# Two-layer transformer trunk with pooling mixer, differential attention and gated feed-forward

A Trainium2 kernel in Tile, and a series of changes to it. Each change is traced through the code, then its result is given.

The kernel keeps the 256-token residual stream in `x_tok` and runs a windowed pooling mixer, a gated feed-forward, differential attention over eight heads and a second feed-forward with the final norm. Most weights stream through `raw` tiles (three slots), are split into a high and a low float32r half in `whi` and `wlo`, and meet the transposed activations on PE, some pairs in a seven-product block scheme with sums in `tsum`, `thi` and `tlo`. Eight PSUM banks `b0` to `b7`, one slot each, hold the products and the transposes, and ScalarE and VectorE evacuate them. Tile tracks the accesses of every tile and sets all semaphores, while pools with `reuse_waits="tile"` take over the bytes of closed ones. At the end `in_order_of_need` models the trace as steps, simulates an order in `walk`, and chains the instructions of PE, DVE, ACT and SP, each in that order, with NoSync edges.

## The inputs

The reference program's inputs, by name, type and shape:

~~~text
x: float32 [1, 256, 2048]
norm_mix: float32 [2, 2048]
norm_ffn: float32 [2, 2048]
pool_w: float32 [1, 4, 512, 512]
pool_scale: float32 [1, 2048]
w_qkv: float32 [1, 2048, 6144]
lambda_q1: float32 [1, 128]
lambda_k1: float32 [1, 128]
lambda_q2: float32 [1, 128]
lambda_k2: float32 [1, 128]
subln_g: float32 [1, 256]
w_o: float32 [1, 2048, 2048]
w_gate: float32 [2, 2048, 5632]
w_up: float32 [2, 2048, 5632]
w_down: float32 [2, 5632, 2048]
final_norm: float32 [2048]
~~~

## The kernel

This version passes the check below.

~~~python
import heapq
import math
from contextlib import ExitStack
import concourse.bass as bass
import concourse.tile as tile
from concourse import mybir
from concourse.masks import make_identity
from concourse._compat import with_exitstack
F32 = mybir.dt.float32
F32R = mybir.dt.float32r
AF = mybir.ActivationFunctionType
ALU = mybir.AluOpType
AX = mybir.AxisListType
PSUM = bass.MemoryType.PSUM
P = 128
S = 256
D = 2048
NK = D // P
NP = NK // 2
DFF = 5632
NG = DFF // 512
H = 8
E = 256
EPS = 1e-6
WARM = 8
LATER = 70
ROUNDS = 3
WINDOWS = (2, 4, 8, 16)
BAND = 3 * P
PLAIN = 2
LAMBDA_INIT = 0.8 - 0.6 * math.exp(-0.3)
QK_SCALE = 128.0 ** -0.5
MASKED = 1.0e30
CHUNKS = (4, 4, 3)
SEVEN = (2, 4, 6)
SEVEN_DOWN = (2, 4, 6)
SEVEN_QKV = (2, 4, 6)
EARLY = (tuple(range(NP)), (4, 6))
LATE = ((0, 1, 3, 5, 4, 2, 6, 7), SEVEN_QKV)
SEVEN_O = (4, 6)
B12, B11, B22, B21 = range(4)
A22, A21, A11, A12, S1, S3, S2, S4 = range(8)
T1, T3, T2, T4 = range(4)
PE, DVE, ACT, SP, POOL = (mybir.EngineType.PE, mybir.EngineType.DVE, mybir.EngineType.Activation,
                          mybir.EngineType.SP, mybir.EngineType.Pool)
SIGNAL = 36
LANDING = 2100
PER_MIB = 2500
class Step:
    def __init__(self, k, ins=None):
        self.k, self.ins, self.engine = k, ins, ins.engine if ins else POOL
        self.dma = bool(ins) and ins.opcode == "DMACopy"
        self.before, self.after = set(), []
        if not ins:
            self.holds = self.lasts = 0
            return
        size = lambda ap: math.prod(c for _, c in list(ap.ap)[1:])
        n = max(size(a) for a in list(ins.outs) + list(ins.ins) if hasattr(a, "ap"))
        if self.dma:
            bytes_ = 4 * math.prod(c for _, c in ins.outs[0].ap)
            self.share = PER_MIB * bytes_ / 2 ** 20
            self.holds, self.lasts = (60 if self.engine == ACT else 330), LANDING + self.share
        elif self.engine == PE:
            n = size(ins.outs[0])
            one = 110 if ins.is_transpose else 14 + n / 2.4 if "float32r" in str(ins.ins[0].dtype) else 14 + n / 0.6
            self.holds, self.lasts = one, one + (0 if ins.is_transpose else 60)
        elif self.engine == DVE:
            if ins.opcode == "TensorScalarPtr":
                self.lasts = 185 + n / 0.96 if n > 8 else 159
            else:
                self.lasts = 152 + n / (1.92 if ins.opcode == "TensorCopy" else 0.96)
            self.holds = max(self.lasts - 80, 60)
        elif self.engine == ACT:
            self.lasts = 165 + n * 0.852
            if ins.opcode == "Activation" and any(hasattr(a, "ap") for a in list(ins.ins)[1:]):
                self.lasts += 100
            self.holds = max(self.lasts - 30, 60)
            if len(ins.outs) > 1:
                self.lasts, self.holds = self.lasts + 190, self.lasts + 160
        else:
            self.holds = self.lasts = 400
def steps_of(instructions):
    steps, seen, slots, users, gates = [], {}, {}, {}, {}
    open_, closed, pool_of = [], None, {}
    for ins in instructions:
        if ins.opcode == "TilePoolBoundary":
            if ins.op == "release":
                past = Step(len(steps))
                past.before = {k for n in seen if pool_of.get(n) == open_[-1] for k in users[n]}
                past.before |= {closed} if closed is not None else set()
                closed = past.k
                steps.append(past)
                open_.pop()
                continue
            open_.append(len(pool_of))
            pool_of.update((t.name, open_[-1]) for t in ins.bass_pool_tiles or ())
            continue
        if not any(hasattr(a, "bass_ap") for a in ins.outs):
            continue
        step = Step(len(steps), ins)
        for writes, args in ((False, ins.ins), (True, ins.outs)):
            for a in args:
                ap = getattr(a, "bass_ap", None)
                if ap is None or not hasattr(ap.tensor, "tag"):
                    continue
                t, dims = ap.tensor, [tuple(d) for d in ap.ap]
                first = ap.offset % dims[0][0]
                last = first + sum((c - 1) * s for s, c in dims[1:])
                alone = writes
                if t.space == PSUM:
                    first, last, alone = 0, 511, True
                if t.name not in seen:
                    seen[t.name], users[t.name], gate = [], [], set()
                    line = slots.setdefault(t.tag, [])
                    bufs = t.bufs or t.tag_meta.bufs
                    if len(line) >= bufs:
                        gate.update(users[line[-bufs]])
                    elif t.name in pool_of and closed is not None:
                        gate.add(closed)
                    if line:
                        gate.add(users[line[-1]][0])
                    line.append(t.name)
                    gates[t.name] = gate
                own = {k for f, l, w, k in seen[t.name] if (w or alone) and f <= last and first <= l}
                step.before |= own or gates[t.name]
                if alone:
                    seen[t.name] = [s for s in seen[t.name] if s[0] < first or s[1] > last or s[3] == step.k]
                seen[t.name].append((first, last, alone, step.k))
                users[t.name].append(step.k)
        step.before.discard(step.k)
        steps.append(step)
    for s in steps:
        for k in s.before:
            steps[k].after.append(s.k)
    return steps
def walk(steps, rank):
    missing = [len(s.before) for s in steps]
    ready, start = [0.0] * len(steps), [0.0] * len(steps)
    engines = (PE, DVE, ACT, SP, POOL)
    free, wire = {e: 0.0 for e in engines}, 0.0
    able, coming = {e: [] for e in engines}, {e: [] for e in engines}
    for s in steps:
        if not s.before:
            heapq.heappush(coming[s.engine], (0.0, s.k))
    for _ in steps:
        now, e = min((free[e] if able[e] else max(free[e], coming[e][0][0]), i)
                     for i, e in enumerate(engines) if able[e] or coming[e])
        e = engines[e]
        while coming[e] and coming[e][0][0] <= now:
            k = heapq.heappop(coming[e])[1]
            heapq.heappush(able[e], (rank[k], k))
        s = steps[heapq.heappop(able[e])[1]]
        start[s.k], free[e] = now, now + s.holds
        end = now + s.lasts
        if s.dma:
            begin = max(now + s.holds, wire)
            wire = begin + s.share
            end = begin + s.lasts
        for k in s.after:
            same = steps[k].engine == e and not s.dma
            ready[k] = max(ready[k], now + s.holds if same else end + SIGNAL)
            missing[k] -= 1
            if not missing[k]:
                heapq.heappush(coming[steps[k].engine], (ready[k], k))
    return start, max(free.values())
def due(steps, start):
    by_start = sorted(steps, key=lambda s: start[s.k])
    at, clock = {}, 0.0
    for s in by_start:
        if s.engine == PE:
            at[s.k], clock = clock, clock + s.holds
    limit = [0.0] * len(steps)
    for s in reversed(by_start):
        limit[s.k] = min([limit[k] - s.lasts - SIGNAL for k in s.after] + [at.get(s.k, clock)])
    return limit
def in_order_of_need(tc):
    steps = steps_of(list(tc.nc.cur_bb.bb.instructions))
    rank = [float(s.k) for s in steps]
    start, end = walk(steps, rank)
    for _ in range(ROUNDS):
        limit = due(steps, start)
        rank = [float(s.k) if s.engine in (PE, SP) else limit[s.k] for s in steps]
        again, span = walk(steps, rank)
        if span < end:
            start, end = again, span
    order = mybir.DependencyInfo(mybir.DependencyClass.NoSync, mybir.DependencyReason.DATA)
    for e in (PE, DVE, ACT, SP):
        line = sorted((s for s in steps if s.engine == e), key=lambda s: start[s.k])
        for one, two in zip(line, line[1:]):
            tc.add_manual_dep(two.ins, one.ins.name, order, reason="order of need")
    return start, end, steps
@with_exitstack
def trunk_kernel(ctx, tc, x_n, gains, scale_in, final_in, subln, lam_in, band, counts_in, dist,
                 pool_w, w_qk, w_v, w_o, w_gu, w_down, out):
    nc = tc.nc
    const = ctx.enter_context(tc.tile_pool(name="const", bufs=1))
    resid = ctx.enter_context(tc.tile_pool(name="resid", bufs=1))
    wraw = ctx.enter_context(tc.tile_pool(name="wraw", bufs=3))
    whl = ctx.enter_context(tc.tile_pool(name="whl", bufs=3))
    tmp = ctx.enter_context(tc.tile_pool(name="tmp", bufs=2))
    psum = ctx.enter_context(tc.tile_pool(name="psum", bufs=1, space=PSUM))
    turn = {"aux": 0, "of": 4}
    def bank(i, shape=(P, 512)):
        return psum.tile(list(shape), F32, name=f"b{i}", tag=f"b{i}")
    def aux(shape=(P, 512)):
        turn["aux"] += 1
        return bank(turn["aux"] % turn["of"], shape)
    gain_sb = const.tile([P, 6, NK], F32, name="gain_sb")
    dist_sb = const.tile([P, 2 * P], F32, name="dist_sb")
    ident = const.tile([P, P], F32, name="ident")
    ones = const.tile([P, P], F32, name="ones")
    nc.vector.memset(ones, 1.0)
    make_identity(nc, ident)
    x_tok = resid.tile([P, 4, 2, 512], F32, name="x_tok")
    def x_at(t, first, count=512):
        j, off = divmod(first, 512)
        return x_tok[:, j, t, off:off + count]
    def pair_shape(seven):
        return [P, 2, 8, P] if seven else [P, 2, 2, S]
    def operand(seven=()):
        return [resid.tile(pair_shape(p in seven), F32R, name="xp", tag=f"xp{p}") for p in range(NP)]
    def tile_of(xp, k):
        return xp[k // 2][:, k % 2]
    def f32(ap):
        return ap.bitcast(F32)
    def load(src):
        raw = wraw.tile([P, 4, 512], F32, name="raw")
        nc.sync.dma_start(out=raw, in_=src)
        return raw
    def halves(raw, lo_block=0):
        hi = whl.tile([P, 4, 512], F32R, name="whi")
        lo = whl.tile([P, 4, 512], F32R, name="wlo")
        nc.scalar.copy(hi[:, lo_block:], raw[:, lo_block:])
        nc.vector.tensor_tensor(lo[:, lo_block:], raw[:, lo_block:], f32(hi[:, lo_block:]), ALU.subtract)
        return hi, lo
    def sums(pool, raw):
        t = pool.tile([P, 4, 512], F32, name="tsum")
        nc.vector.tensor_tensor(t[:, T1:T3 + 1], raw[:, B11:B22 + 1],
                                raw[:, B12:B12 + 1].broadcast_to([P, 2, 512]), ALU.add)
        nc.vector.tensor_tensor(t[:, T2], t[:, T1], raw[:, B22], ALU.add)
        nc.vector.tensor_tensor(t[:, T4], t[:, T2], raw[:, B21], ALU.add)
        return t
    def sum_halves(pool, t, bufs):
        hi = pool.tile([P, 4, 512], F32R, name="thi", bufs=bufs)
        lo = pool.tile([P, 4, 512], F32R, name="tlo", bufs=bufs)
        nc.scalar.copy(hi, t)
        nc.vector.tensor_tensor(lo, t, f32(hi), ALU.subtract)
        return hi, lo
    M1, M6, M7, P5, P3, P4, M2, X = range(8)
    C11, C12, C21, C22 = M2, P3, P4, X
    def group(steps, pool, by_bank=0, bufs=1):
        plan = []
        for a, seven, src in steps:
            if seven:
                plan.append([(M1, [(A11, 0, B11)]), (M2, [(A12, 0, B21)]), (M6, [(S2, 1, T2)]), (M7, [(S3, 1, T3)]),
                             (P5, [(S1, 1, T1)]), (P3, [(S4, 0, B22)]), (P4, [(A22, 1, T4)])])
            else:
                plan.append([(C11, [((0, 0), 0, B11), ((1, 0), 0, B21)]), (C12, [((0, 0), 0, B12), ((1, 0), 0, B22)]),
                             (C21, [((0, 1), 0, B11), ((1, 1), 0, B21)]), (C22, [((0, 1), 0, B12), ((1, 1), 0, B22)])])
        left = {}
        for step in plan:
            for b, parts in step:
                left[b] = left.get(b, 0) + 3 * len(parts)
        ps = {}
        def prepared(seven, src):
            raw = load(src)
            t = sums(pool, raw) if seven else None
            w = [halves(raw, B11 if seven else 0)]
            if seven:
                w.append(sum_halves(pool, t, bufs))
            return w
        def products(a, seven, w, b, parts):
            first = b not in ps
            if first:
                ps[b] = bank(b)
            for at, which, block in parts:
                hi, lo = w[which]
                if seven:
                    ah, al = a[:, 0, at], a[:, 1, at]
                else:
                    k, t = at
                    if a.shape[2] == 8:
                        slot = ((A11, A21), (A12, A22))[k][t]
                        ah, al = a[:, 0, slot], a[:, 1, slot]
                    else:
                        ah, al = (a[:, k, i, t * P:(t + 1) * P] for i in range(2))
                for x, y in ((ah, hi), (ah, lo), (al, hi)):
                    left[b] -= 1
                    nc.tensor.matmul(ps[b], x, y[:, block], start=first, stop=(left[b] == 0))
                    first = False
        head = len(steps) - by_bank
        for (a, seven, src), step in zip(steps[:head], plan[:head]):
            w = prepared(seven, src)
            for b, parts in step:
                products(a, seven, w, b, parts)
        if by_bank:
            ws = [prepared(seven, src) for a, seven, src in steps[head:]]
            for n in range(len(plan[head])):
                for (a, seven, src), step, w in zip(steps[head:], plan[head:], ws):
                    products(a, seven, w, *step[n])
        return ps
    def combined(ps, pool):
        if M1 not in ps:
            return [[ps[C11], ps[C12]], [ps[C21], ps[C22]]]
        m1, u2, u3, p5 = (pool.tile([P, 512], F32, name=f"c{i}") for i in ("11", "12", "21", "22"))
        nc.scalar.copy(m1, ps[M1])
        nc.vector.tensor_tensor(u2, ps[M6], m1, ALU.add)
        nc.vector.tensor_tensor(m1, ps[M2], m1, ALU.add)
        nc.vector.tensor_tensor(u3, ps[M7], u2, ALU.add)
        nc.scalar.copy(p5, ps[P5])
        nc.vector.tensor_tensor(u2, p5, u2, ALU.subtract)
        nc.vector.tensor_tensor(p5, p5, u3, ALU.subtract)
        nc.vector.tensor_tensor(u2, ps[P3], u2, ALU.add)
        nc.vector.tensor_tensor(u3, ps[P4], u3, ALU.add)
        if X in ps:
            nc.vector.tensor_tensor(p5, ps[X], p5, ALU.add)
        return [[m1, u2], [u3, p5]]
    def rsqrt(ss, n, cols):
        v, s, t, r = (tmp.tile([P, 8], F32, name=f"rs_{x}") for x in "vstr")
        v, s, t, r = v[:, :cols], s[:, :cols], t[:, :cols], r[:, :cols]
        nc.vector.tensor_scalar(v, ss, 1.0 / n, EPS, ALU.mult, ALU.add)
        nc.scalar.activation(s, v, AF.Sqrt)
        nc.vector.reciprocal(s, s)
        nc.vector.tensor_tensor(t, s, s, ALU.mult)
        nc.vector.scalar_tensor_tensor(t, t, -0.5, v, ALU.mult, ALU.mult)
        nc.vector.scalar_tensor_tensor(r, t, 1.5, s, ALU.add, ALU.mult)
        return r
    def square_sum(ss, t, j):
        sq = tmp.tile([P, 512], F32, name="sq", bufs=1)
        nc.scalar.activation(sq, x_at(t, j * 512), AF.Square, accum_out=ss[:, t, j:j + 1])
    def row_scale(ss):
        tot = tmp.tile([P, 2], F32, name="ss_tot")
        nc.vector.tensor_reduce(tot, ss, AX.X, ALU.add)
        r = tmp.tile([P, 2], F32, name="r_tok", bufs=3)
        nc.vector.tensor_copy(r, rsqrt(tot, D, 2))
        return r
    def split(dst, src, gain):
        nc.scalar.activation(dst[:, 0, :], src, AF.Copy, scale=gain)
        nc.vector.scalar_tensor_tensor(dst[:, 1, :], src, gain, f32(dst[:, 0, :]), ALU.mult, ALU.subtract)
    def pair(dst, src, gains, seven):
        ps = aux((P, 2, 2, P))
        for i in range(2):
            for t in range(2):
                nc.tensor.transpose(ps[:, i, 1 - t if seven else t], src(i, t), ident)
        if not seven:
            if gains is None:
                both = ps.rearrange("p i t s -> p i (t s)")
                nc.scalar.copy(dst[:, :, 0], both)
                nc.vector.tensor_tensor(dst[:, :, 1], both, f32(dst[:, :, 0]), ALU.subtract)
            else:
                for i in range(2):
                    split(dst[:, i], ps[:, i].rearrange("p t s -> p (t s)"), gains[i])
            return
        e = tmp.tile([P, 8, P], F32, name="e", bufs=1)
        for i, at in ((0, slice(A21, A11 + 1)), (1, slice(A22, A12 + 1, A12 - A22))):
            nc.scalar.activation(e[:, at], ps[:, i], AF.Copy, scale=1.0 if gains is None else gains[i])
        nc.vector.tensor_tensor(e[:, S1:S3 + 1], e[:, A21:A11 + 1], e[:, A22:A21 + 1], ALU.subtract)
        nc.vector.tensor_tensor(e[:, S2], e[:, S1], e[:, A11], ALU.subtract)
        nc.vector.tensor_tensor(e[:, S4], e[:, A12], e[:, S2], ALU.add)
        nc.scalar.copy(dst[:, 0], e)
        nc.vector.tensor_tensor(dst[:, 1], e, f32(dst[:, 0]), ALU.subtract)
    def transposed(xp, j, gain, seven=()):
        for p in (2 * j, 2 * j + 1):
            pair(xp[p], lambda i, t: x_at(t, (2 * p + i) * P, P),
                 [gain_sb[:, gain, 2 * p + i:2 * p + i + 1] for i in range(2)], p in seven)
    xq = operand(SEVEN)
    ss = tmp.tile([P, 2, 4], F32, name="ss")
    with tc.tile_pool(name="start", bufs=1, reuse_waits="tile") as st:
        warm = tmp.tile([P, 8], F32, name="warm", bufs=1)
        nc.scalar.activation(warm[:, 0:1], ones[:, 0:1], AF.Sqrt)
        wp = aux()
        for _ in range(WARM):
            nc.tensor.matmul(wp[:, 0:P], ones, ones, start=True, stop=True)
        w_pool = [st.tile([P, 4, 512], F32, name=f"w{g}") for g in range(PLAIN)]
        scale_sb = st.tile([P, D], F32, name="scale_sb")
        band_raw = st.tile([P, 4, BAND], mybir.dt.bfloat16, name="band_raw")
        nc.scalar.dma_start(out=gain_sb, in_=gains)
        counts = st.tile([P, 8], F32, name="counts")
        ss_in = tmp.tile([P, 2, 4], F32, name="ss")
        def load_x(j):
            nc.sync.dma_start(out=x_tok[:, j], in_=x_n[j])
        def load_w(g, i):
            nc.sync.dma_start(out=w_pool[g][:, 2 * i:2 * i + 2], in_=pool_w[g, :, 2 * i:2 * i + 2])
        load_x(0)
        load_w(0, 0)
        load_x(1)
        load_w(0, 1)
        load_x(2)
        load_x(3)
        load_w(1, 0)
        load_w(1, 1)
        w_pool.append(load(pool_w[2]))
        nc.sync.dma_start(out=band_raw, in_=band)
        w_pool.append(load(pool_w[3]))
        nc.sync.dma_start(out=scale_sb, in_=scale_in)
        band_sb = st.tile([P, 4, BAND], F32R, name="band_sb")
        nc.scalar.dma_start(out=counts, in_=counts_in)
        counts = counts.rearrange("p (g t) -> p g t", t=2)
        xt, yp, y, zp, w_hl = {}, {}, {}, {}, {}
        whole = lambda g, at: g == 0 or g == 1 and at < 2
        def squares(j):
            for t in range(2):
                square_sum(ss_in, t, j)
        def turned(g):
            xt[g] = [st.tile([P, 2, S], F32, name="xt", bufs=3) if whole(g, 2 * i) else
                     st.tile([P, 2, 2, S], F32R, name="xt_hl", bufs=4) for i in range(2)]
            for i in range(2):
                ps = aux((P, 2, S))
                for k in range(2):
                    for t in range(2):
                        nc.tensor.transpose(ps[:, k, t * P:(t + 1) * P], x_at(t, (4 * g + 2 * i + k) * P, P), ident)
                for k in range(2):
                    at = 2 * i + k
                    gain = gain_sb[:, 0, 4 * g + at:4 * g + at + 1]
                    if whole(g, at):
                        nc.vector.tensor_scalar(xt[g][i][:, k], ps[:, k], gain, None, ALU.mult)
                    else:
                        split(xt[g][i][:, k], ps[:, k], gain)
        def halved(g, blocks):
            if g not in w_hl:
                w_hl[g] = [whl.tile([P, 4, 512], F32R, name=n) for n in ("whi", "wlo")]
            (hi, lo), raw = w_hl[g], w_pool[g]
            nc.scalar.copy(hi[:, blocks], raw[:, blocks])
            nc.vector.tensor_tensor(lo[:, blocks], raw[:, blocks], f32(hi[:, blocks]), ALU.subtract)
        def product(g, some):
            if some[0] == 0:
                yp[g] = [bank(4 + 2 * (g % 2) + t) for t in range(2)]
            for at in some:
                for t in range(2):
                    a, rows = xt[g][at // 2][:, at % 2], slice(t * P, (t + 1) * P)
                    if whole(g, at):
                        nc.tensor.matmul(yp[g][t], a[:, rows], w_pool[g][:, at], start=(at == 0), stop=(at == 3))
                        continue
                    hi, lo = w_hl[g]
                    for j, (u, v) in enumerate(((a[:, 0, rows], hi), (a[:, 0, rows], lo), (a[:, 1, rows], hi))):
                        nc.tensor.matmul(yp[g][t], u, v[:, at], start=(at == 0 and j == 0), stop=(at == 3 and j == 2))
        def scaled_halves(g):
            y[g] = [st.tile([P, 2, 512], F32R, name="y_hl", bufs=4) for _ in range(2)]
            for t in range(2):
                split(y[g][t], yp[g][t], r_in[:, t:t + 1])
        def means(g):
            zp[g] = [bank(2 + t) for t in range(2)]
            own = lambda t: band_sb[:, g, t * P:(t + 1) * P]
            for j in range(2):
                nc.tensor.matmul(zp[g][0], own(0), y[g][0][:, j], start=(j == 0), stop=(j == 1))
            for j in range(2):
                nc.tensor.matmul(zp[g][1], own(1), y[g][1][:, j], start=(j == 0), stop=False)
            for j in range(2):
                nc.tensor.matmul(zp[g][1], own(2), y[g][0][:, j], start=False, stop=(j == 1))
        def residual(g):
            cols = slice(g * 512, (g + 1) * 512)
            for t in range(2):
                z = st.tile([P, 512], F32, name="z", bufs=2)
                nc.vector.scalar_tensor_tensor(z, zp[g][t], counts[:, g, t:t + 1], scale_sb[:, cols], ALU.mult, ALU.mult)
                nc.vector.tensor_tensor(x_at(t, g * 512), z, x_at(t, g * 512), ALU.add)
                square_sum(ss, t, g)
        def onward(g):
            transposed(xq, g, 2, SEVEN)
        turned(0)
        product(0, (0,))
        turned(1)
        product(0, (1, 2, 3))
        for j in range(4):
            squares(j)
        r_in = row_scale(ss_in)
        halved(1, slice(2, 4))
        turned(2)
        turn["of"] = 2
        product(1, (0, 1))
        halved(2, slice(0, 2))
        scaled_halves(0)
        product(1, (2, 3))
        halved(2, slice(2, 4))
        nc.vector.tensor_copy(band_sb, band_raw)
        product(2, (0, 1))
        means(0)
        residual(0)
        halved(3, slice(0, 4))
        turned(3)
        product(2, (2, 3))
        scaled_halves(1)
        means(1)
        residual(1)
        onward(0)
        product(3, (0, 1, 2, 3))
        scaled_halves(2)
        means(2)
        onward(1)
        with tc.high_priority(-100):
            residual(2)
        scaled_halves(3)
        with tc.high_priority(-LATER):
            means(3)
            residual(3)
            onward(2)
            onward(3)
    turn["of"] = 4
    nc.sync.dma_start(out=dist_sb, in_=dist)
    def finish(cs, ys, final_sb, ss):
        for t in range(2):
            part = tmp.tile([P, 64], F32, name="part", bufs=2)
            nc.vector.tensor_reduce(part[:, 0:1], ss[:, t, 0:2], AX.X, ALU.add)
            for b in range(2):
                for h in range(2):
                    first = 1024 + b * 512 + h * S
                    mine = slice(h * S, (h + 1) * S)
                    nc.vector.tensor_tensor(x_at(t, first, S), cs[t][b][:, mine], x_at(t, first, S), ALU.add)
                    sq = tmp.tile([P, 512], F32, name="sq", bufs=1)
                    at = 1 + 2 * b + h
                    nc.scalar.activation(sq[:, :S], x_at(t, first, S), AF.Square, accum_out=part[:, at:at + 1])
                nc.vector.tensor_tensor(ys[1][:, t, b], x_at(t, 1024 + b * 512), final_sb[1][:, b * 512:(b + 1) * 512], ALU.mult)
            tot = tmp.tile([P, 2], F32, name="ss_tot")
            nc.vector.tensor_reduce(tot[:, 0:1], part[:, 0:5], AX.X, ALU.add)
            rt = rsqrt(tot[:, 0:1], D, 1)
            rows = slice(t * P, (t + 1) * P)
            nc.scalar.activation(ys[1][:, t, 0], ys[1][:, t, 0], AF.Copy, scale=rt)
            nc.scalar.dma_start(out=out[rows, 1024:1536], in_=ys[1][:, t, 0])
            for b in range(2):
                nc.vector.tensor_scalar(ys[0][:, t, b], ys[0][:, t, b], rt, None, ALU.mult)
            nc.sync.dma_start(out=out[rows, 0:1024], in_=ys[0][:, t].rearrange("p b n -> p (b n)"))
            nc.vector.tensor_scalar(ys[1][:, t, 1], ys[1][:, t, 1], rt, None, ALU.mult)
            nc.sync.dma_start(out=out[rows, 1536:2048], in_=ys[1][:, t, 1])
    def ffn(layer, xq, ss, next_op, next_gain):
        ss_next = tmp.tile([P, 2, 4], F32, name="ss")
        r = row_scale(ss)
        with tc.tile_pool(name=f"ffn{layer}", bufs=1, reuse_waits="tile") as hp:
            g0 = 0
            ys = []
            for c, n in enumerate(CHUNKS):
                last = c == len(CHUNKS) - 1
                hp_tiles = []
                if last and next_op is None:
                    final_sb = [hp.tile([P, 1024], F32, name="final_sb", tag=f"h{6 + i}") for i in range(2)]
                    for i in range(2):
                        nc.scalar.dma_start(out=final_sb[i], in_=final_in[:, i * 1024:(i + 1) * 1024])
                for g in range(g0, g0 + n):
                    by_seven = SEVEN if g else SEVEN[1:]
                    cs = combined(group([(xq[p], p in by_seven, w_gu[layer][g, p]) for p in range(NP)], hp), hp)
                    for t in range(2):
                        gate, up = cs[t]
                        nc.scalar.activation(gate, gate, AF.Silu, scale=r[:, t:t + 1])
                        nc.vector.scalar_tensor_tensor(up, up, r[:, t:t + 1], gate, ALU.mult, ALU.mult)
                    for i in range(2):
                        at = 2 * (g - g0) + i
                        ht = hp.tile(pair_shape(at in SEVEN_DOWN), F32R, name="h", tag=f"h{at}")
                        pair(ht, lambda k, t: cs[t][1][:, (2 * i + k) * P:(2 * i + k + 1) * P], None, at in SEVEN_DOWN)
                        hp_tiles.append(ht)
                for o in range(2):
                    if last and o == 1:
                        pre = tmp.tile([P, 8], F32, name="warm", bufs=1)
                        nc.scalar.activation(pre[:, 0:1], x_at(0, 0, 1), AF.Square)
                        nc.scalar.activation(pre[:, 0:1], pre[:, 0:1], AF.Sqrt)
                    ends = last and o and next_op is None
                    by_seven = () if ends else SEVEN_DOWN
                    cs = combined(group([(hp_tiles[i], i in by_seven, w_down[layer][o, 2 * g0 + i])
                                         for i in range(2 * n)], hp, 2 if ends else 0), hp)
                    if ends:
                        finish(cs, ys, final_sb, ss_next)
                        continue
                    for b, t in ((0, 0), (0, 1), (1, 0), (1, 1)):
                        j = 2 * o + b
                        nc.vector.tensor_tensor(x_at(t, j * 512), cs[t][b], x_at(t, j * 512), ALU.add)
                        if last:
                            square_sum(ss_next, t, j)
                        if last and next_op is None:
                            if b == 0 and t == 0:
                                ys.append([hp.tile([P, 2, 2, 512], F32, name="y", tag=("tsum", "thi")[i]) for i in range(2)])
                                ys = ys[0]
                            nc.vector.tensor_tensor(ys[o][:, t, b], x_at(t, j * 512),
                                                    final_sb[o][:, b * 512:(b + 1) * 512], ALU.mult)
                        if last and t and next_op is not None:
                            transposed(next_op, j, next_gain, SEVEN_QKV)
                g0 += n
        return ss_next
    xp = operand(SEVEN_QKV)
    ss = ffn(0, xq, ss, xp, 3)
    ss_next = tmp.tile([P, 2, 4], F32, name="ss")
    with tc.tile_pool(name="attn", bufs=1, reuse_waits="tile") as ap_, ExitStack() as heads:
        hq = heads.enter_context(tc.tile_pool(name="qk_sums", bufs=1, reuse_waits="tile"))
        at = heads.enter_context(tc.tile_pool(name="attn_tmp", bufs=2, reuse_waits="tile"))
        small = ap_.tile([P, 64], F32, name="small")
        qs_col, subln_sb, lam_sb, lp, le, neg_lam, gs = (
            small[:, a:b] for a, b in ((0, 2), (2, 4), (4, 8), (8, 10), (10, 12), (12, 13), (14, 16)))
        nc.sync.dma_start(out=subln_sb, in_=subln)
        nc.sync.dma_start(out=lam_sb, in_=lam_in)
        r_col = row_scale(ss)
        nc.vector.tensor_scalar(qs_col, r_col, QK_SCALE, None, ALU.mult)
        nc.vector.tensor_tensor(lp, lam_sb[:, 0:2], lam_sb[:, 2:4], ALU.mult)
        l_ps = aux()
        nc.tensor.matmul(l_ps[:, 0:2], ones, lp, start=True, stop=True)
        nc.scalar.activation(le, l_ps[:, 0:2], AF.Exp)
        nc.vector.scalar_tensor_tensor(neg_lam, le[:, 1:2], -LAMBDA_INIT, le[:, 0:1], ALU.add, ALU.subtract)
        nc.vector.tensor_scalar(gs, subln_sb, 1.0 - LAMBDA_INIT, None, ALU.mult)
        aT = []
        def scaled(cs, scales):
            for b, scale in enumerate(scales):
                for t in range(2):
                    nc.scalar.activation(cs[t][b], cs[t][b], AF.Copy, scale=scale[:, t:t + 1])
            return cs
        def transpose_probs(h, probs):
            a_t = ap_.tile([P, 3, P], F32, name=f"aT{h}")
            tr_ps = aux()
            for qb in range(2):
                for kb in range(qb + 1):
                    o0 = kb * S + qb * P
                    nc.tensor.transpose(tr_ps[:, o0:o0 + P], probs[qb][:, kb * P:(kb + 1) * P], ident)
            nc.scalar.copy(a_t[:, 0:2], tr_ps[:, 0:S].rearrange("p (b q) -> p b q", q=P))
            nc.scalar.copy(a_t[:, 2], tr_ps[:, S + P:])
            aT.append(a_t)
        def head(h, qk):
            bias = at.tile([P, 2 * P], F32, name="bias", bufs=1)
            nc.vector.tensor_scalar(bias, dist_sb, -(2.0 ** (-8.0 * (h + 1) / H)), None, ALU.mult)
            probs = []
            for qb in range(2):
                nk = (qb + 1) * P
                b_ap = bias[:, P:] if qb == 0 else bias
                ps_t, inv = [], []
                for c in range(2):
                    sc = aux()
                    nc.tensor.matmul(sc[:, :nk], qk[:, 0, c, qb * P:(qb + 1) * P], qk[:, 1, c, :nk], start=True, stop=True)
                    s = at.tile([P, S], F32, name="s_sb", bufs=3)
                    nc.vector.tensor_tensor(s[:, :nk], sc[:, :nk], b_ap, ALU.add)
                    m = at.tile([P, 1], F32, name="m_neg", bufs=3)
                    nc.vector.tensor_reduce(m, s[:, :nk], AX.X, ALU.max, negate=True)
                    p = at.tile([P, S], F32, name="p_sb", bufs=4)
                    l = at.tile([P, 1], F32, name="l_sum", bufs=3)
                    nc.scalar.activation(p[:, :nk], s[:, :nk], AF.Exp, bias=m, accum_out=l)
                    iv = at.tile([P, 1], F32, name="l_inv", bufs=4)
                    nc.vector.reciprocal(iv, l)
                    ps_t.append(p)
                    inv.append(iv)
                nc.vector.tensor_tensor(inv[1], inv[1], neg_lam, ALU.mult)
                p1 = at.tile([P, S], F32, name="p1_sb")
                nc.vector.tensor_scalar(p1[:, :nk], ps_t[1][:, :nk], inv[1], None, ALU.mult)
                a = at.tile([P, S], F32, name="a_sb")
                nc.vector.scalar_tensor_tensor(a[:, :nk], ps_t[0][:, :nk], inv[0], p1[:, :nk], ALU.mult, ALU.add)
                probs.append(a)
            transpose_probs(h, probs)
        for g in range(4):
            order, by_seven = LATE if g else EARLY
            cs = combined(group([(xp[p], p in by_seven, w_qk[g, p]) for p in order], hq, bufs=2), hq)
            cs = scaled(cs, (qs_col, r_col))
            for u in range(2):
                qk = at.tile([P, 2, 2, S], F32, name="qk")
                for b in range(2):
                    tp = aux((P, 2, S))
                    for c in range(2):
                        for t in range(2):
                            nc.tensor.transpose(tp[:, c, t * P:(t + 1) * P],
                                                cs[t][b][:, (2 * u + c) * P:(2 * u + c + 1) * P], ident)
                    nc.scalar.copy(qk[:, b], tp)
                head(2 * g + u, qk)
        heads.close()
        op_ = heads.enter_context(tc.tile_pool(name="out", bufs=1, reuse_waits="tile"))
        at = heads.enter_context(tc.tile_pool(name="out_tmp", bufs=2, reuse_waits="tile"))
        oT = [None] * NP
        for g in range(2):
            order, by_seven = LATE if g else EARLY
            cs = scaled(combined(group([(xp[p], p in by_seven, w_v[g, p]) for p in order], op_, bufs=2), op_), (r_col, r_col))
            for h in range(4 * g, 4 * g + 4):
                v = [cs[t][h % 4 // 2][:, h % 2 * E:(h % 2 + 1) * E] for t in range(2)]
                op = aux((P, 2, E))
                nc.tensor.matmul(op[:, 0, :], aT[h][:, 0], v[0], start=True, stop=True)
                nc.tensor.matmul(op[:, 1, :], aT[h][:, 1], v[0], start=True, stop=False)
                nc.tensor.matmul(op[:, 1, :], aT[h][:, 2], v[1], start=False, stop=True)
                oss = at.tile([P, 2], F32, name="o_ss")
                for t in range(2):
                    sq = tmp.tile([P, 512], F32, name="sq", bufs=1)[:, :E]
                    nc.scalar.activation(sq, op[:, t, :], AF.Square, accum_out=oss[:, t:t + 1])
                ro = rsqrt(oss, E, 2)
                on = tmp.tile([P, 2, E], F32, name="o_n", tag="e", bufs=1)
                for t in range(2):
                    nc.scalar.activation(on[:, t, :], op[:, t, :], AF.Copy, scale=ro[:, t:t + 1])
                oT[h] = (resid if g else op_).tile(pair_shape(h in SEVEN_O), F32R, name=f"oT{h}", tag=f"xp{h}" if g else f"oT{h}")
                pair(oT[h], lambda i, t: on[:, t, i * P:(i + 1) * P], [gs[:, i:i + 1] for i in range(2)], h in SEVEN_O)
        xq = operand(SEVEN)
        for g in range(2):
            cs = combined(group([(oT[p], p in SEVEN_O, w_o[g, p]) for p in range(NP)], op_, bufs=2), op_)
            for b in range(2):
                j = 2 * g + b
                for t in range(2):
                    nc.vector.tensor_tensor(x_at(t, j * 512), cs[t][b], x_at(t, j * 512), ALU.add)
                    square_sum(ss_next, t, j)
                transposed(xq, j, 4, SEVEN)
    ffn(1, xq, ss_next, None, None)
    in_order_of_need(tc)
def _steps(w, left, right):
    a = w.reshape(-1, 2, P, w.shape[1])
    one, two = a[..., left], a[..., right]
    return [two[:, 0], one[:, 0], two[:, 1], one[:, 1]]
def _pairs(w, columns):
    import numpy as np
    out = np.empty((len(columns), w.shape[0] // (2 * P), P, 4, 512), np.float32)
    for g, (left, right) in enumerate(columns):
        for i, block in enumerate(_steps(w, left, right)):
            out[g, :, :, i] = block
    return out
def _constants():
    import ml_dtypes
    import numpy as np
    band = np.zeros((P, 4, 3, P), np.float32)
    counts = np.empty((P, 4, 2), np.float32)
    for g, w in enumerate(WINDOWS):
        full = np.zeros((S, S), np.float32)
        for i in range(S):
            n = min(i + 1, w)
            full[i + 1 - n:i + 1, i] = 1.0
            full[i, i] -= n
            counts[i % P, g, i // P] = 1.0 / n
        band[:, g, 0] = full[:P, :P]
        band[:, g, 1] = full[P:, P:]
        band[:, g, 2] = full[:P, P:]
    band = band.reshape(P, 4, BAND).astype(ml_dtypes.bfloat16)
    q, k = np.arange(P)[:, None], np.arange(P)[None, :]
    dist = np.empty((P, 2 * P), np.float32)
    dist[:, :P] = P + q - k
    dist[:, P:] = np.where(q >= k, q - k, MASKED)
    return band, counts.reshape(P, 8), dist
def kernel(**inputs):
    import numpy as np
    import concourse.bacc as bacc
    from concourse.bass_utils import run_bass_kernel_spmd
    a = {n: np.asarray(v) for n, v in inputs.items()}
    x = a["x"].reshape(S, D)
    by_part = lambda v: v.reshape(-1, P).T
    band, counts, dist = _constants()
    wq = a["w_qkv"][0]
    wide = [(slice(g * 1024, g * 1024 + 512), slice(g * 1024 + 512, g * 1024 + 1024)) for g in range(2)]
    heads = [(slice(g * 512, g * 512 + 512), slice(D + g * 512, D + g * 512 + 512)) for g in range(4)]
    both = [(slice(g * 512, g * 512 + 512), slice(DFF + g * 512, DFF + g * 512 + 512)) for g in range(NG)]
    arrays = {
        "x_n": x.reshape(2, P, 4, 512).transpose(2, 1, 0, 3),
        "gains": np.stack([by_part(v) for v in (
            a["norm_mix"][0], a["pool_scale"][0], a["norm_ffn"][0], a["norm_mix"][1], a["norm_ffn"][1],
            a["final_norm"])], axis=1),
        "scale_in": np.broadcast_to(a["pool_scale"][0], (P, D)),
        "final_in": np.broadcast_to(a["final_norm"], (P, D)),
        "subln": by_part(a["subln_g"][0]),
        "lam_in": np.stack([a["lambda_q1"][0], a["lambda_q2"][0], a["lambda_k1"][0], a["lambda_k2"][0]], axis=1),
        "band": band,
        "counts": counts,
        "dist": dist,
        "pool_w": a["pool_w"][0].reshape(4, 4, P, 512).transpose(0, 2, 1, 3),
        "w_qk": _pairs(wq[:, :2 * D], heads),
        "w_v": _pairs(wq[:, 2 * D:], wide),
        "w_o": _pairs(a["w_o"][0], wide),
    }
    for l in range(2):
        arrays[f"w_gu{l}"] = _pairs(np.concatenate([a["w_gate"][l], a["w_up"][l]], axis=1), both)
        arrays[f"w_down{l}"] = _pairs(a["w_down"][l], wide)
    arrays = {n: np.ascontiguousarray(v) for n, v in arrays.items()}
    nc = bacc.Bacc("TRN2", target_bir_lowering=False, num_devices=1, dynamic_dma_scratch_size=1024)
    t = {n: nc.dram_tensor(n, v.shape, mybir.dt.from_np(v.dtype), kind="ExternalInput").ap() for n, v in arrays.items()}
    out = nc.dram_tensor("out_t", (S, D), F32, kind="ExternalOutput").ap()
    with tile.TileContext(nc) as tc:
        trunk_kernel(tc, t["x_n"], t["gains"], t["scale_in"], t["final_in"], t["subln"], t["lam_in"],
                     t["band"], t["counts"], t["dist"], t["pool_w"], t["w_qk"], t["w_v"], t["w_o"],
                     [t["w_gu0"], t["w_gu1"]], [t["w_down0"], t["w_down1"]], out)
    r = run_bass_kernel_spmd(nc, [arrays], core_ids=[0])
    return np.ascontiguousarray(np.asarray(r.results[0]["out_t"])).reshape(1, S, D)
~~~

## The check

Each version is built for the chip and then run in the instruction-level simulator with its race detector on. The run must end, and the outputs must be finite and agree with the reference within bounds. A version can fail by a data race (a PSUM bank conflict among them), a semaphore race, a deadlock, NaN or inf, wrong values, a read of memory that it has not written, or a refusal by the build. The simulator fills memory that was never written with NaN and refuses most reads of bytes that still belong to an earlier tile. Tile gives a tile its slot at its first write; tiles of one tag take their slots in the order in which the code first writes them, while other ready work may be reordered; a deadlock over slots is found when the kernel is built.

## Change 1, to the kernel above

~~~diff
--- before.py
+++ after.py
@@ -752,7 +752,7 @@
     nc = bacc.Bacc("TRN2", target_bir_lowering=False, num_devices=1, dynamic_dma_scratch_size=1024)
     t = {n: nc.dram_tensor(n, v.shape, mybir.dt.from_np(v.dtype), kind="ExternalInput").ap() for n, v in arrays.items()}
     out = nc.dram_tensor("out_t", (S, D), F32, kind="ExternalOutput").ap()
-    with tile.TileContext(nc) as tc:
+    with tile.TileContext(nc, linearize=True) as tc:
         trunk_kernel(tc, t["x_n"], t["gains"], t["scale_in"], t["final_in"], t["subln"], t["lam_in"],
                      t["band"], t["counts"], t["dist"], t["pool_w"], t["w_qk"], t["w_v"], t["w_o"],
                      [t["w_gu0"], t["w_gu1"]], [t["w_down0"], t["w_down1"]], out)
~~~

The change passes `linearize=True` to `tile.TileContext`, and leaves the kernel body with its closing call of `in_order_of_need` as it was. Two things are to be checked: whether the edges that `in_order_of_need` adds through `tc.add_manual_dep` agree with the order that `linearize=True` imposes, and whether each tile's slot, such as one of `whi`, is released by instructions that precede its first write in that order.

`in_order_of_need` sorts each engine's steps by their start in `walk` and chains neighbours with `tc.add_manual_dep(two.ins, one.ins.name, order, ...)`. On ACT the body traces `nc.scalar.activation(warm[:, 0:1], ones[:, 0:1], AF.Sqrt)` before `nc.scalar.dma_start(out=gain_sb, in_=gains)`. That DMA has an empty `before`, so `walk` starts it at 0; the DMA into `counts`, equally free, starts at 60. The activation reads `ones`, whose memset lasts 152 + 128 / 0.96 = 285; with `SIGNAL` it cannot start before 321, whatever the ranks. The ACT chain begins `gain_sb`, `counts`, `warm`.

`linearize=True` keeps the traced order, in which the activation precedes the `gain_sb` DMA. The activation waits for the `counts` DMA, that one for the `gain_sb` DMA, and that one for the activation. The circle is closed with no slot in it.

`whi` has three slots. `halves` writes a new tile after the products of the tile three back were traced, also where `by_bank` prepares two steps together, so slots fit. The edges alone stop the scheduling done on leaving `tile.TileContext`.

Verdict: it deadlocks.

Result: the version deadlocked.

~~~text
DeadlockException: Deadlock detected!
  line 755, in kernel: with tile.TileContext(nc, linearize=True) as tc:
~~~

## Change 2, to the kernel above

~~~diff
--- before.py
+++ after.py
@@ -47,13 +47,10 @@
 LANDING = 2100
 PER_MIB = 2500
 class Step:
-    def __init__(self, k, ins=None):
-        self.k, self.ins, self.engine = k, ins, ins.engine if ins else POOL
-        self.dma = bool(ins) and ins.opcode == "DMACopy"
+    def __init__(self, k, ins):
+        self.k, self.ins, self.engine = k, ins, ins.engine
+        self.dma = ins.opcode == "DMACopy"
         self.before, self.after = set(), []
-        if not ins:
-            self.holds = self.lasts = 0
-            return
         size = lambda ap: math.prod(c for _, c in list(ap.ap)[1:])
         n = max(size(a) for a in list(ins.outs) + list(ins.ins) if hasattr(a, "ap"))
         if self.dma:
@@ -80,20 +77,18 @@
         else:
             self.holds = self.lasts = 400
 def steps_of(instructions):
-    steps, seen, slots, users, gates = [], {}, {}, {}, {}
-    open_, closed, pool_of = [], None, {}
+    steps, seen, slots, users = [], {}, {}, {}
+    base, below, place = 0, [], {}
     for ins in instructions:
         if ins.opcode == "TilePoolBoundary":
             if ins.op == "release":
-                past = Step(len(steps))
-                past.before = {k for n in seen if pool_of.get(n) == open_[-1] for k in users[n]}
-                past.before |= {closed} if closed is not None else set()
-                closed = past.k
-                steps.append(past)
-                open_.pop()
+                base = below.pop()
                 continue
-            open_.append(len(pool_of))
-            pool_of.update((t.name, open_[-1]) for t in ins.bass_pool_tiles or ())
+            below.append(base)
+            for t in ins.bass_pool_tiles or ():
+                if t.tag not in place and t.space != PSUM:
+                    first, base = base, base + (t.bufs or t.tag_meta.bufs) * (-(-t.tag_meta.max_size_bytes // (32 * P)) * 32)
+                    place[t.tag] = first, base
             continue
         if not any(hasattr(a, "bass_ap") for a in ins.outs):
             continue
@@ -106,26 +101,23 @@
                 t, dims = ap.tensor, [tuple(d) for d in ap.ap]
                 first = ap.offset % dims[0][0]
                 last = first + sum((c - 1) * s for s, c in dims[1:])
-                alone = writes
-                if t.space == PSUM:
-                    first, last, alone = 0, 511, True
                 if t.name not in seen:
-                    seen[t.name], users[t.name], gate = [], [], set()
+                    seen[t.name], users[t.name] = [], []
                     line = slots.setdefault(t.tag, [])
                     bufs = t.bufs or t.tag_meta.bufs
                     if len(line) >= bufs:
-                        gate.update(users[line[-bufs]])
-                    elif t.name in pool_of and closed is not None:
-                        gate.add(closed)
-                    if line:
-                        gate.add(users[line[-1]][0])
+                        step.before.update(users[line[-bufs]])
+                    elif t.tag in place:
+                        first_, last_ = place[t.tag]
+                        for tag, (f, l) in place.items():
+                            if tag != t.tag and f < last_ and first_ < l:
+                                for name in slots.get(tag, ()):
+                                    step.before.update(users[name])
                     line.append(t.name)
-                    gates[t.name] = gate
-                own = {k for f, l, w, k in seen[t.name] if (w or alone) and f <= last and first <= l}
-                step.before |= own or gates[t.name]
-                if alone:
+                step.before.update(k for f, l, w, k in seen[t.name] if (w or writes) and f <= last and first <= l)
+                if writes:
                     seen[t.name] = [s for s in seen[t.name] if s[0] < first or s[1] > last or s[3] == step.k]
-                seen[t.name].append((first, last, alone, step.k))
+                seen[t.name].append((first, last, writes, step.k))
                 users[t.name].append(step.k)
         step.before.discard(step.k)
         steps.append(step)
~~~

In `steps_of` the change replaces `gates`, the pool-release steps and the whole-bank PSUM rule with address ranges in `place` and waits at a tile's first access only. Two things are to be checked: whether first writes of tiles of one tag stay in code order in the order `walk` gives, and whether accesses to one PSUM bank keep the order Tile requires.

`gate.add(users[line[-1]][0])` is gone, so two `whi` tiles with free slots are ordered only by ready time and rank. Bank accesses are compared by element range: the Square of `op[:, 0, :]` and the matmuls into `op[:, 1, :]` share no edge, though Tile serializes such a pair of two engines on one bank of a tile. Both orders are missing from the graph. The circle below needs neither gap.

Tile `small` of pool `attn` is first accessed by the DMA into `subln_sb`, columns 2 and 3, and only that step gets the waits from `place`. The DMA into `lam_sb`, columns 4 to 7, overlaps nothing, so its `before` is empty. SP ranks by `float(s.k)`. Fourteen other SP DMAs are free: twelve of the start block, `dist_sb`, and pair 0's `raw`. So `lam_sb` starts at 14 × 330 = 4620. Pair 1's load needs a `raw` slot back, not before 2640 + 330 + 4600 = 7570.

The chain puts pair 1's load behind `lam_sb`. `small` takes bytes of `ffn(0)`'s pool, whose tiles are released only after products of later pairs. Those products need the loads behind `lam_sb`: the circle closes.

Verdict: it deadlocks.

Result: the version deadlocked.

~~~text
DeadlockException: Deadlock detected!
  line 747, in kernel: with tile.TileContext(nc) as tc:
~~~

## Change 3, to the kernel above

~~~diff
--- before.py
+++ after.py
@@ -47,13 +47,10 @@
 LANDING = 2100
 PER_MIB = 2500
 class Step:
-    def __init__(self, k, ins=None):
-        self.k, self.ins, self.engine = k, ins, ins.engine if ins else POOL
-        self.dma = bool(ins) and ins.opcode == "DMACopy"
+    def __init__(self, k, ins):
+        self.k, self.ins, self.engine = k, ins, ins.engine
+        self.dma = ins.opcode == "DMACopy"
         self.before, self.after = set(), []
-        if not ins:
-            self.holds = self.lasts = 0
-            return
         size = lambda ap: math.prod(c for _, c in list(ap.ap)[1:])
         n = max(size(a) for a in list(ins.outs) + list(ins.ins) if hasattr(a, "ap"))
         if self.dma:
@@ -80,20 +77,18 @@
         else:
             self.holds = self.lasts = 400
 def steps_of(instructions):
-    steps, seen, slots, users, gates = [], {}, {}, {}, {}
-    open_, closed, pool_of = [], None, {}
+    steps, seen, slots, users = [], {}, {}, {}
+    base, below, place = 0, [], {}
     for ins in instructions:
         if ins.opcode == "TilePoolBoundary":
             if ins.op == "release":
-                past = Step(len(steps))
-                past.before = {k for n in seen if pool_of.get(n) == open_[-1] for k in users[n]}
-                past.before |= {closed} if closed is not None else set()
-                closed = past.k
-                steps.append(past)
-                open_.pop()
+                base = below.pop()
                 continue
-            open_.append(len(pool_of))
-            pool_of.update((t.name, open_[-1]) for t in ins.bass_pool_tiles or ())
+            below.append(base)
+            for t in ins.bass_pool_tiles or ():
+                if t.tag not in place and t.space != PSUM:
+                    first, base = base, base + (t.bufs or t.tag_meta.bufs) * (-(-t.tag_meta.max_size_bytes // (32 * P)) * 32)
+                    place[t.tag] = first, base
             continue
         if not any(hasattr(a, "bass_ap") for a in ins.outs):
             continue
@@ -106,26 +101,25 @@
                 t, dims = ap.tensor, [tuple(d) for d in ap.ap]
                 first = ap.offset % dims[0][0]
                 last = first + sum((c - 1) * s for s, c in dims[1:])
-                alone = writes
-                if t.space == PSUM:
-                    first, last, alone = 0, 511, True
                 if t.name not in seen:
-                    seen[t.name], users[t.name], gate = [], [], set()
+                    seen[t.name], users[t.name] = [], []
                     line = slots.setdefault(t.tag, [])
                     bufs = t.bufs or t.tag_meta.bufs
                     if len(line) >= bufs:
-                        gate.update(users[line[-bufs]])
-                    elif t.name in pool_of and closed is not None:
-                        gate.add(closed)
+                        step.before.update(users[line[-bufs]])
+                    elif t.tag in place:
+                        first_, last_ = place[t.tag]
+                        for tag, (f, l) in place.items():
+                            if tag != t.tag and f < last_ and first_ < l:
+                                for name in slots.get(tag, ()):
+                                    step.before.update(users[name])
                     if line:
-                        gate.add(users[line[-1]][0])
+                        step.before.add(users[line[-1]][0])
                     line.append(t.name)
-                    gates[t.name] = gate
-                own = {k for f, l, w, k in seen[t.name] if (w or alone) and f <= last and first <= l}
-                step.before |= own or gates[t.name]
-                if alone:
+                step.before.update(k for f, l, w, k in seen[t.name] if (w or writes) and f <= last and first <= l)
+                if writes:
                     seen[t.name] = [s for s in seen[t.name] if s[0] < first or s[1] > last or s[3] == step.k]
-                seen[t.name].append((first, last, alone, step.k))
+                seen[t.name].append((first, last, writes, step.k))
                 users[t.name].append(step.k)
         step.before.discard(step.k)
         steps.append(step)
~~~

The change models pool reuse in `steps_of` by address ranges in `place`, drops the whole-bank PSUM rule, and applies slot waits at a tile's first access, keeping the `users[line[-1]][0]` edge. Two things are to be checked: whether later writes to disjoint parts of a tile still follow the release of its slot, and whether accesses to one PSUM bank keep the order Tile requires.

Slot and byte waits go to the step that first names a tile; for `small` of pool `attn` that is the DMA into `subln_sb`, columns 2 and 3. The DMA into `lam_sb`, columns 4 to 7, has an empty `before`. The tag edge holds `pool_w[3]` until `pool_w[2]` has landed, so twelve SP DMAs go first and `lam_sb` starts at 3960. Some 6.9 MiB, at `Step`'s four bytes an element, precede it on the wire: it lands near 19.6 us, and DVE can then compute `lp`.

Each `zp` bank is written whole, so the graph keeps `means(0)`, `residual(0)`, `means(1)` in order on `b2`. Before `means(0)` PE has, after the `WARM` matmuls, 12 matmuls of 867, 24 of 227 and 24 transposes of 110, that is 18.5 us from 3.7 us. DVE has about 9 us of work from 12 us on, falls idle, and takes `lp` ahead of `residual(0)`.

As built, `residual(0)` waits for `lp`, `lp` for `lam_sb`, `lam_sb` for bytes of `ffn(0)`'s tiles, and those for products of `xq` that need the residuals. `zp[0][0]` keeps the one slot of `b2`, and the first matmul of `means(1)` never gets it.

Verdict: it deadlocks.

Result: the version deadlocked.

~~~text
DeadlockException: Deadlock detected!
Tile b2_332 (needed by I-334, InstMatmult from kernel.py::439) is waiting for a slot of tag 'b2' (without tag= or offset=, a tile's tag is its name) of pool 'psum' (bufs=1); all of that tag's slots are held by b2_272.
If the tiles on a line above must be live at the same time, raise bufs= for their tag or give some of them another tag.
  line 749, in kernel: with tile.TileContext(nc) as tc:
~~~

## Change 4, to the kernel above

~~~diff
--- before.py
+++ after.py
@@ -80,20 +80,18 @@
         else:
             self.holds = self.lasts = 400
 def steps_of(instructions):
-    steps, seen, slots, users, gates = [], {}, {}, {}, {}
-    open_, closed, pool_of = [], None, {}
+    steps, seen, slots, users = [], {}, {}, {}
+    base, below, place = 0, [], {}
     for ins in instructions:
         if ins.opcode == "TilePoolBoundary":
             if ins.op == "release":
-                past = Step(len(steps))
-                past.before = {k for n in seen if pool_of.get(n) == open_[-1] for k in users[n]}
-                past.before |= {closed} if closed is not None else set()
-                closed = past.k
-                steps.append(past)
-                open_.pop()
+                base = below.pop()
                 continue
-            open_.append(len(pool_of))
-            pool_of.update((t.name, open_[-1]) for t in ins.bass_pool_tiles or ())
+            below.append(base)
+            for t in ins.bass_pool_tiles or ():
+                if t.tag not in place and t.space != PSUM:
+                    first, base = base, base + (t.bufs or t.tag_meta.bufs) * (-(-t.tag_meta.max_size_bytes // (32 * P)) * 32)
+                    place[t.tag] = first, base
             continue
         if not any(hasattr(a, "bass_ap") for a in ins.outs):
             continue
@@ -106,26 +104,23 @@
                 t, dims = ap.tensor, [tuple(d) for d in ap.ap]
                 first = ap.offset % dims[0][0]
                 last = first + sum((c - 1) * s for s, c in dims[1:])
-                alone = writes
-                if t.space == PSUM:
-                    first, last, alone = 0, 511, True
                 if t.name not in seen:
-                    seen[t.name], users[t.name], gate = [], [], set()
+                    seen[t.name], users[t.name] = [], []
                     line = slots.setdefault(t.tag, [])
                     bufs = t.bufs or t.tag_meta.bufs
                     if len(line) >= bufs:
-                        gate.update(users[line[-bufs]])
-                    elif t.name in pool_of and closed is not None:
-                        gate.add(closed)
-                    if line:
-                        gate.add(users[line[-1]][0])
+                        step.before.update(users[line[-bufs]])
+                    elif t.tag in place:
+                        first_, last_ = place[t.tag]
+                        for tag, (f, l) in place.items():
+                            if tag != t.tag and f < last_ and first_ < l:
+                                for name in slots.get(tag, ()):
+                                    step.before.update(users[name])
                     line.append(t.name)
-                    gates[t.name] = gate
-                own = {k for f, l, w, k in seen[t.name] if (w or alone) and f <= last and first <= l}
-                step.before |= own or gates[t.name]
-                if alone:
+                step.before.update(k for f, l, w, k in seen[t.name] if (w or writes) and f <= last and first <= l)
+                if writes:
                     seen[t.name] = [s for s in seen[t.name] if s[0] < first or s[1] > last or s[3] == step.k]
-                seen[t.name].append((first, last, alone, step.k))
+                seen[t.name].append((first, last, writes, step.k))
                 users[t.name].append(step.k)
         step.before.discard(step.k)
         steps.append(step)
~~~

The change rewrites the dependency part of `steps_of` around address ranges in `place`, without `gates`, `closed` or the PSUM case, and leaves class `Step` as it was. Two things are to be checked: whether tiles of one tag, such as `whi` or `b0`, are first written in code order under `walk`, and whether every write to a tile, not only its first, follows its slot's release.

`b0` has one slot, so `len(line) >= bufs` holds from its second tile on, and the first access of each later bank tile waits for all `users` of the one before. `whi` has three slots, and no edge leads from one tile's first write to the next. That order is left to ready times and ranks, a gap in the graph that the following circle does not need.

`step.before.update(users[line[-bufs]])` and the loop over `place` run only under `if t.name not in seen`. Tile `small` is first named by the DMA into `subln_sb`. The DMA into `lam_sb` writes other columns and reads only DRAM, so its `before` stays empty. On SP, ranked by code order, it follows fourteen free DMAs and starts at 14 × 330 = 4620. Every further weight load of `ffn(0)` waits for a `raw` slot, whose tile has not landed by then.

The added chain therefore sets the loads of pairs 1 to 7 behind `lam_sb`. Pool `attn` takes the bytes of `ffn(0)`'s pool, so `lam_sb` waits for that pool's tiles. Their release waits for products on the loads behind `lam_sb`. No instruction of the circle can be placed.

Verdict: it deadlocks.

Result: the version deadlocked.

~~~text
DeadlockException: Deadlock detected!
  line 750, in kernel: with tile.TileContext(nc) as tc:
~~~

## Change 5, to the kernel above

~~~diff
--- before.py
+++ after.py
@@ -47,13 +47,10 @@
 LANDING = 2100
 PER_MIB = 2500
 class Step:
-    def __init__(self, k, ins=None):
-        self.k, self.ins, self.engine = k, ins, ins.engine if ins else POOL
-        self.dma = bool(ins) and ins.opcode == "DMACopy"
+    def __init__(self, k, ins):
+        self.k, self.ins, self.engine = k, ins, ins.engine
+        self.dma = ins.opcode == "DMACopy"
         self.before, self.after = set(), []
-        if not ins:
-            self.holds = self.lasts = 0
-            return
         size = lambda ap: math.prod(c for _, c in list(ap.ap)[1:])
         n = max(size(a) for a in list(ins.outs) + list(ins.ins) if hasattr(a, "ap"))
         if self.dma:
@@ -81,19 +78,17 @@
             self.holds = self.lasts = 400
 def steps_of(instructions):
     steps, seen, slots, users, gates = [], {}, {}, {}, {}
-    open_, closed, pool_of = [], None, {}
+    base, below, place = 0, [], {}
     for ins in instructions:
         if ins.opcode == "TilePoolBoundary":
             if ins.op == "release":
-                past = Step(len(steps))
-                past.before = {k for n in seen if pool_of.get(n) == open_[-1] for k in users[n]}
-                past.before |= {closed} if closed is not None else set()
-                closed = past.k
-                steps.append(past)
-                open_.pop()
+                base = below.pop()
                 continue
-            open_.append(len(pool_of))
-            pool_of.update((t.name, open_[-1]) for t in ins.bass_pool_tiles or ())
+            below.append(base)
+            for t in ins.bass_pool_tiles or ():
+                if t.tag not in place and t.space != PSUM:
+                    first, base = base, base + (t.bufs or t.tag_meta.bufs) * (-(-t.tag_meta.max_size_bytes // (32 * P)) * 32)
+                    place[t.tag] = first, base
             continue
         if not any(hasattr(a, "bass_ap") for a in ins.outs):
             continue
@@ -115,8 +110,12 @@
                     bufs = t.bufs or t.tag_meta.bufs
                     if len(line) >= bufs:
                         gate.update(users[line[-bufs]])
-                    elif t.name in pool_of and closed is not None:
-                        gate.add(closed)
+                    elif t.tag in place:
+                        low, high = place[t.tag]
+                        for tag, (f, l) in place.items():
+                            if tag != t.tag and f < high and low < l:
+                                for name in slots.get(tag, ()):
+                                    gate.update(users[name])
                     if line:
                         gate.add(users[line[-1]][0])
                     line.append(t.name)
@@ -683,7 +682,6 @@
                     square_sum(ss_next, t, j)
                 transposed(xq, j, 4, SEVEN)
     ffn(1, xq, ss_next, None, None)
-    in_order_of_need(tc)
 def _steps(w, left, right):
     a = w.reshape(-1, 2, P, w.shape[1])
     one, two = a[..., left], a[..., right]
~~~

The change replaces the pool-release steps in `steps_of` with address ranges in `place`, and removes the call of `in_order_of_need` from `trunk_kernel`. Two things are to be checked: whether Tile's own schedule finds a slot for every tile, including those of pools with `reuse_waits="tile"`, without the added edges, and whether every data dependency is kept by Tile's tracking rather than by those NoSync edges.

`steps_of` and `Step` are reached only from `in_order_of_need`, and `trunk_kernel` no longer calls it, so the address ranges in `place` add no edge. In the trace, each first write follows every access of the tile whose slot it takes. `xt_hl` has four slots and five tiles: the fifth is written in `turned(3)`, after `product(1, (2, 3))` read the first. `y_hl` has four and eight: `scaled_halves(2)` follows `means(0)`. At most two `raw` tiles are in use together. Pools that share bytes, such as `start`, `ffn0` and `attn`, open one after another, so the tiles under a new pool's bytes have all their accesses earlier. Tile keeps first writes of a tag in code order, hence the earliest unplaced instruction always finds its operands written and its slot released. No circle can form.

The removed edges were of `DependencyClass.NoSync`, which fix an order and carry no wait. Reads after writes, such as `lo` from `hi` in `halves`, and rewrites of `x_tok` are found in each tile's access history, and Tile sets their semaphores. Pairs of two engines on one bank of a PSUM tile are serialized in the same way. Every dependency remains.

Verdict: it passes the check.

Result: the version passed the check.

## Change 6, to the kernel above

~~~diff
--- before.py
+++ after.py
@@ -683,7 +683,6 @@
                     square_sum(ss_next, t, j)
                 transposed(xq, j, 4, SEVEN)
     ffn(1, xq, ss_next, None, None)
-    in_order_of_need(tc)
 def _steps(w, left, right):
     a = w.reshape(-1, 2, P, w.shape[1])
     one, two = a[..., left], a[..., right]
~~~

The change removes the call of `in_order_of_need` at the end of `trunk_kernel`, so the order of instructions is left to Tile's scheduler and its priorities. Two things are to be checked: whether that scheduler gives every tile a slot without a cycle of waits, the `tc.high_priority(-LATER)` block included, and whether reuse of the `aux` banks and pool bytes is ordered without the removed NoSync edges.

The block under `tc.high_priority(-LATER)` traces `means(3)`, `residual(3)`, `onward(2)` and `onward(3)`. `means(3)` needs `b2` and `b3`, last read by `residual(2)`, traced before it; the `onward` calls alternate `b0` and `b1`, each evacuated inside its `pair`. Work of `ffn(0)` may be placed ahead of the block, and pair 0 opens only `b4` to `b7`. The later use of `b0` to `b3` in `ffn(0)` as `M1`, `M6`, `M7` and `P5` cannot overtake, because first writes of a tag keep code order. `raw`, `whi` and `wlo` give way likewise: `halved(3)` is traced before the first `halves`. In the trace each first write follows every access of the tile whose slot it takes, and a priority chooses among ready instructions only, so the earliest unplaced one is never barred by a later tile, and no circle of waits arises.

A bank tile is released when all its accessors are done, and the next tile of its tag waits for that release. A tile of pool `ffn0` waits for the `start` tiles on its bytes under `reuse_waits="tile"`. The deleted edges were `mybir.DependencyClass.NoSync`, which order issue without a semaphore. Removing them takes away no wait, and reuse stays ordered.

Verdict: it passes the check.

Result: the version passed the check.
